# A change to a kernel

A Trainium2 kernel in raw Bass. Each change is traced through the code before it is run; then its result is given, and at the end why.

## The inputs

From the reference program:

~~~python
D_MODEL = 1024
BATCH = 1
SEQ = 512
DEPTH = 1
DEC_BATCH = 8
DEC_SEQ = 4
PAST_LEN = 2048
PAGE_SIZE = 128
HEAD_DIM = 64
ATTN_WIDTH = D_MODEL // 2
ATTN_HEADS = ATTN_WIDTH // HEAD_DIM
SSM_WIDTH = D_MODEL - ATTN_WIDTH
SSM_GROUP_CH = 16
SSM_GROUPS = SSM_WIDTH // SSM_GROUP_CH
SSM_STATE = 64
WINDOWS = (128, 512, 2048)
DILATIONS = (1, 4, 16)
MAX_WINDOW = 2048
N_BUCKETS = 32
MAX_EXACT = 16
BUCKET_MAX_DIST = 2048
N_EXPERT_GROUPS = 4
EXPERTS_PER_GROUP = 4
EXPERT_TOP_K = 2
D_EXPERT = 512
NORM_EPS = 1e-6
DT_MIN = 1e-3
DT_MAX = 1e-1
F32 = jnp.float32
kernel_name = "hymba_dilated_s5_hmoe_step"
~~~

The reference program's inputs, by name, type and shape:

~~~text
x_prompt: float32 [1, 512, 1024]
x_sample: float32 [8, 4, 1024]
c_prompt: float32 [1, 1024]
c_sample: float32 [8, 1024]
cache_k: float32 [1, 8, 2048, 8, 64]
cache_v: float32 [1, 8, 2048, 8, 64]
state_ssm_re: float32 [1, 8, 32, 64]
state_ssm_im: float32 [1, 8, 32, 64]
rel_bias: float32 [32, 8]
ada_w: float32 [1, 1024, 6144]
ada_b: float32 [1, 6144]
norm1_g: float32 [1, 1024]
w_in: float32 [1, 1024, 2048]
ssm_a_re: float32 [1, 32, 64]
ssm_a_im: float32 [1, 32, 64]
ssm_log_dt: float32 [1, 32]
ssm_b_re: float32 [1, 32, 64, 16]
ssm_b_im: float32 [1, 32, 64, 16]
ssm_c_re: float32 [1, 32, 16, 64]
ssm_c_im: float32 [1, 32, 16, 64]
ssm_d: float32 [1, 32, 16]
glu_a: float32 [1, 32, 16, 16]
glu_b: float32 [1, 32, 16, 16]
attn_out_g: float32 [1, 512]
ssm_out_g: float32 [1, 512]
w_out: float32 [1, 1024, 1024]
norm2_g: float32 [1, 1024]
router_g_w: float32 [1, 1024, 4]
router_g_b: float32 [1, 4]
router_e_w: float32 [1, 4, 1024, 4]
router_e_b: float32 [1, 4, 4]
w_gate: float32 [1, 4, 4, 1024, 512]
w_up: float32 [1, 4, 4, 1024, 512]
w_down: float32 [1, 4, 4, 512, 1024]
final_norm_g: float32 [1024]
~~~

## The kernel

This version passes the check below. Parts that the changes do not touch are left out, as marked.

~~~python
from contextlib import ExitStack
import numpy as np
import concourse.bass as bass
from concourse import mybir
F32 = mybir.dt.float32
U32 = mybir.dt.uint32
I32 = mybir.dt.int32
ALU = mybir.AluOpType
ACT = mybir.ActivationFunctionType
AX = mybir.AxisListType
P = 128
D = 1024
KD = D // P
SEQ = 512
NSEQ, TDEC = 8, 4
NS = NSEQ * TDEC
NTOK = SEQ + NS
HALF = NTOK // 2
TW = [P] * (SEQ // P) + [NS]
NT = len(TW)
QT = SEQ // P
HEADS, DH = 8, 64
AW = HEADS * DH
NC = NSEQ + 1
PAST = 2048
WINDOWS, DILATIONS = (128, 512, 2048), (1, 4, 16)
BUCKETS, MAX_EXACT = 32, 16
GRP, GC, ST = 32, 16, 64
STT = GRP * ST // P
# ... lines 30 to 38 left out
CK = len(CROWS)
CB = CK // P
DK = CK + NS
SLOT = 4096
R1 = 4
R2 = 6
N_ADA, N_WIN = 12, 4
IT_ADA, IT_WIN = 0, N_ADA
IT_OH = IT_WIN + N_WIN
# ... lines 48 to 65 left out
def _constants():
# ... lines 67 to 77 left out
    for g in range(2):
        seq = 4 * g + p // 32
        tok = np.arange(NS)
# ... lines 81 to 93 left out
    cols, at = {}, 0
# ... lines 95 to 112 left out
NPAR = _at
# ... lines 114 to 120 left out
def build(nc, I, O):
    ctx = ExitStack()
    with ctx:
        _build(nc, I, O, ctx)
def _build(nc, I, O, ctx):
    B0 = 16512
    def at(name, shape, off, dt=F32):
        assert off % 32 == 0 and B0 + off + 4 * int(np.prod(shape[1:])) <= 229368, name
        return nc.alloc_sbuf_tensor_at(name, shape, dt, offset=B0 + off)
    def sem(name):
        return ctx.enter_context(nc.semaphore(name))
    RING, E, C, SM = 0, 65536, 98304, 98304 + 6656
    HT, QK, V, U = 106496, 123904, 141312, 151552
    TAB, W = 160256, 176640
    ring = [at(f"ring{i}", [P, SLOT], RING + 16384 * i) for i in range(R1)]
    bt = [at("bt_re", [P, STT, P], E), at("bt_im", [P, STT, P], E + 8192)]
    ct = [at("ct_re", [P, STT, 32], E + 16384), at("ct_im", [P, STT, 32], E + 18432)]
    s5_at = [[E + 20480 + 2048 * i for i in range(6)],
             [QK + 2048 * i for i in range(4)] + [V + 2048 * i for i in range(2)]]
    xr, xi, gr, gi, hr, hi = [[at(f"s5_{n}{b}", [P, 4, CH], s5_at[b][i]) for b in range(2)]
                              for i, n in enumerate(("xr", "xi", "gr", "gi", "hr", "hi"))]
    ering = [at(f"ering{i}", [P, SLOT], RING + 16384 * i) for i in range(R2)]
    NCC = CONST.shape[1]
    assert NCC * 4 <= 6656, NCC
    const = at("const", [P, NCC], C)
    def cst(name, rows=P):
        a, b = CCOL[name]
        return const[0:rows, a:b]
    sm_at = [SM]
    def small(name, cols, rows=P, dt=F32):
        t = at(name, [rows, cols], sm_at[0], dt)
        sm_at[0] += (4 * cols + 31) // 32 * 32
        assert sm_at[0] <= HT, name
        return t
    mag, cth, sth = small("mag", 16), small("cth", 16), small("sth", 16)
    ctab33 = small("tab33", 8, BUCKETS + 1)
# ... lines 157 to 159 left out
    ctmp = small("ctmp", 16)
    stat = small("stat", 64)
    dstat = small("dstat", 64)
    rssm = small("rssm", 8)
    nbias = small("nbias", 2 * NS)
# ... lines 165 to 176 stand in the diff
    cosT, sinT = at("cosT", [P, STT, CH], TAB), at("sinT", [P, STT, CH], TAB + 8192)
    xt = at("xt", [P, 2, D], W)
    hb = at("hb", [P, 2, D], W + 8192)
    par = at("par", [P, NPAR], W + 8192)
    bbr, bbi = at("bbr", [P, STT, GC], W + 8192 + 2304), at("bbi", [P, STT, GC], W + 8192 + 3328)
    bt1, bt2 = at("bt1", [P, STT, GC], W + 8192 + 4352), at("bt2", [P, STT, GC], W + 8192 + 5376)
    pr = at("pr", [P, 20, 16], W + 8192 + 6400)
    assert NPAR * 4 <= 2304 and 6400 + 1280 <= 8192
    modP, modS = at("modP", [P, 2, D], W + 16384), at("modS", [NS, 2, D], W + 24576)
    bpad = [at("bpad_re", [P, STT, P], W + 16384), at("bpad_im", [P, STT, P], W + 24576)]
    cT, cE, cS = [at(n, [P, KD, NC], W + 32768 + 288 * i) for i, n in enumerate(("cT", "cE", "cS"))]
# ... lines 188 to 201 left out
    padT = at("padT", [BUCKETS + 1, 4, P], W + 27904)
    x2 = at("x2", [P, NT, D], QK)
    mod3P = at("mod3P", [P, 3, D], QK + 20480)
    mod3S = at("mod3S", [NS, 3, D], TAB)
    xt3 = at("xt3", [P, 2, D], W)
    h2 = at("h2", [P, 2, D], W + 8192)
    pt1, pt2 = at("pt1", [P, 2, D], W + 16384), at("pt2", [P, D], W + 24576)
    rw = at("rw", [P, KD, 20], W + 28672)
    rb = at("rb", [1, 20], W + 29312)
    rt_at = [TAB + 12288]
    def rt(name, shape, dt=F32):
# ... lines 213 to 218 left out
    lg = rt("logits", [P, NT, 20])
    g4a, g4b, g4c = [rt(n, [P, NT, 4]) for n in ("g4a", "g4b", "g4c")]
# ... lines 221 to 248 left out
    fgain = at("fgain", [P, D], QK + 20480)
    yg = at("yg", [P, NT, 2, D], RING)
    fo = at("fo", [P, 2, D], W + 16384)
    ps = nc.alloc_psum_tensor("ps", [P, 8, 512], F32)
    mod_d = nc.dram_tensor("mod_d", [NC, 6 * D], F32).ap()
    g_d = nc.dram_tensor("g_d", [HEADS, 640], F32).ap()
    h2_d = nc.dram_tensor("h2_d", [NTOK, D], F32).ap()
    y_d = nc.dram_tensor("y_d", [NTILE * P, D], F32).ap()
    made = {}
    def s(name):
        if name not in made:
            made[name] = sem("s_" + name)
        return made[name]
    rfull = [sem(f"ring_full{i}") for i in range(R1)]
    efull = [sem(f"ering_full{i}") for i in range(R2)]
    s_x = [sem(f"x_full{i}") for i in range(2)]
    s_modst = [sem(f"mod_stored{i}") for i in range(2)]
# ... lines 266 to 272 left out
    def wait_item(eng, i):
        eng.wait_ge(rfull[i % R1], 16 * (i // R1 + 1))
    def used(eng, i):
        if i < IT_WIN:
            eng.wait_ge(s("ada"), i + 1)
        elif i < IT_OH:
# ... lines 279 to 283 left out
        elif i == IT_OH:
# ... lines 285 to 287 left out
            eng.wait_ge(s("dS") if c < 4 else s("dOp"), 4 * g + c % 4 + 1)
        else:
            eng.wait_ge(s("woS"), NT)
    def tok(j):
        return slice(j * P, j * P + TW[j])
# ... lines 293 to 308 stand in the diff
            r = ring[i % R1]
            if i < IT_WIN:
                c = i - IT_ADA
                dst, src = r[:, :].rearrange("p (k n) -> p k n", k=KD), ada_v[:, :, 512 * c:512 * (c + 1)]
            elif i < IT_OH:
                c = i - IT_WIN
                dst, src = r[:, :].rearrange("p (k n) -> p k n", k=KD), win_v[:, :, 512 * c:512 * (c + 1)]
            elif i == IT_OH:
                dst, src = r[0:BUCKETS + 1, 0:TDEC * DK], I["oh_decode"]
            elif i < IT_WO:
                g, m = divmod(i - IT_KV, 8)
                n = 4 * g + m % 4
                dst, src = r[:, 0:4 * CK], I["cache_v" if m >= 4 else "cache_k"][n]
            else:
                c = i - IT_WO
                dst, src = r[:, :].rearrange("p (k n) -> p k n", k=KD), wo_v[:, :, 512 * c:512 * (c + 1)]
            sp.dma_start(dst, src).then_inc(rfull[i % R1], 16)
        def x_tile(j):
# ... lines 327 to 349 stand in the diff
        sp.wait_ge(s("z"), 24)
        for h in range(HEADS):
            if h == 2:
                item(IT_KV + 2)
                item(IT_KV + 3)
            if h >= 2:
                sp.wait_ge(s("S"), QT * (h - 1))
            sp.dma_start(toep[:, h % 2, :], bass.AP(g_d.tensor, 640 * h, [[1, P], [1, SEQ]]))\
                .then_inc(s_toep[h % 2], 16)
        for i in range(IT_KV + 4, N_ITEMS):
            item(i)
        sp.wait_ge(s("gluo"), QT + 1)
# ... lines 362 to 367 stand in the diff
            sp.dma_start(mod3S[t:NS:TDEC, :, :], mod_d[1:NC, 2 * D:5 * D].rearrange("a (v n) -> a v n", v=3))\
              .then_inc(s("mod3"), 16)
        sp.wait_ge(s("attT"), NT)
        sp.wait_ge(s("ssmst"), 32)
        sp.dma_start(rw[:, :, :], I["router_w"]).then_inc(s("mod3"), 16)
        sp.dma_start(rb[:, :], I["router_b"]).then_inc(s("mod3"), 16)
        for j in range(NT):
            if j >= 2:
                sp.wait_ge(s("x2"), j - 1)
            sp.dma_start(xt3[0:TW[j], j % 2, :], I["x"][tok(j), :]).then_inc(s_x3[j % 2], 16)
        done = (s("egate"), s("eup"), s("ey"))
        def expert(e, u):
            for w, (name, k) in enumerate((("w_gate", KD), ("w_up", KD), ("w_down", FE // P))):
                yield (w, ering[3 * u + w][:, :].rearrange("p (k n) -> p k n", k=k),
                       I[name][bass.ds(e, 1)].rearrange("a (k p) n -> p (a k) n", p=P))
        for u in range(2):
            for w, dst, src in expert(u, u):
# ... lines 385 to 389 left out
                sp.dma_start(dst, src).then_inc(efull[m], 16)
        with sp.Fori(1, NE // 2) as i:
            for u in range(2):
                for w, dst, src in expert(2 * i + u, u):
                    sp.wait_ge(done[w], 2 * i + (u - 1))
                    sp.dma_start(dst, src).then_inc(efull[3 * u + w], 16)
        sp.wait_ge(s("eid"), 1)
        pairs = sp.value_load(npair[0:1, 0:1], min_val=0, max_val=EXTRA // 2)
        with sp.Fori(0, EXTRA // 2) as i:
            with sp.If(pairs > i):
                for u in range(2):
                    e = sp.value_load(eidi[0:1, bass.ds(2 * i + u, 1)], min_val=0, max_val=NE - 1)
                    for w, dst, src in expert(e, u):
                        sp.wait_ge(done[w], 2 * i + (NE + u - 1))
                        sp.dma_start(dst, src).then_inc(efull[3 * u + w], 16)
        sp.wait_ge(s("statest"), 16)
        sp.wait_ge(s("kvst"), 48)
        sp.wait_ge(s("ssmst"), 32)
        for b in range(2):
            sp.wait_ge(s_fst[b], 16 * ((NT - b + 1) // 2))
# ... lines 410 to 439 stand in the diff
        for t in range(TDEC):
            for n in range(4):
                ins = pool.tensor_copy(padT[:, t, 32 * n + t:32 * n + 32:TDEC], ctab33[:, :])
                o(ins)
# ... lines 444 to 447 left out
        for h in range(HEADS):
# ... lines 449 to 456 left out
        pool.dma_start(h0v(gr[0]), I["h0_re"]).then_inc(s("h0"), 16)
        pool.dma_start(h0v(gi[0]), I["h0_im"]).then_inc(s("h0"), 16)
# ... lines 459 to 474 left out
        for n, a in enumerate((hr, hi)):
# ... lines 476 to 478 left out
        pool.wait_ge(s("sq"), NT + 1)
        pool.dma_start(glu[:, 0, :, :], I["glu_a"]).then_inc(s("glul"), 16)
        pool.dma_start(glu[:, 1, :, :], I["glu_b"]).then_inc(s("glul"), 16)
        pool.dma_start(y_d[NE * P:NTILE * P, :], I["zero"].partition_broadcast(EXTRA * P)).then_inc(s("yzero"), 16)
        pool.dma_start(O["ssm_s"], states[:, :]).then_inc(s("statest"), 16)
        pool.wait_ge(s("kvst"), 48)
        for i in range(16):
# ... lines 486 to 488 left out
            cs, sn = cosT[:, tq, :], sinT[:, tq, :]
# ... lines 490 to 513 left out
        for j in range(NT):
            w = TW[j]
# ... lines 516 to 523 left out
            pool.dma_start(h2_d[tok(j), :], h2[0:w, j % 2, :]).then_inc(s_h2st[j % 2], 16)
# ... lines 525 to 543 left out
        for j in range(NT):
            w = TW[j]
# ... lines 546 to 549 left out
        for j in range(NT):
            w = TW[j]
            g2 = mod3P[0:w, 1, :] if j < QT else mod3S[0:w, 0, :]
            pool.wait_ge(s("endld"), 96)
            pool.wait_ge(s("ysum"), j + 1)
            a = yg[0:w, j, 0, :]
            pool.tensor_tensor(a, a, g2, ALU.mult).then_inc(s("ygate"), 1)
    @block.scalar
    def _(act):
# ... lines 559 to 603 stand in the diff
            dst = qkT[:, 4 * kind + c, 0:HALF] if kind < 2 else uT[:, c, 0:HALF]
            f(dst, ps[:, z % 2, 0:HALF], ACT.Copy, scale=DH ** -0.5 if kind == 0 else 1.0).then_inc(s("za"), 1)
        act.wait_ge(s("za"), 12)
        act.wait_ge(s("zd"), 12)
        act.wait_ge(s("ve"), NT)
# ... lines 609 to 611 left out
        for st in range(HEADS * QT):
# ... lines 613 to 618 left out
            f(Sb[:, st % 2, 0:m], ps[:, st % 2, 0:m], ACT.Exp, bias=stat[:, 26 + st % 2:27 + st % 2],
              accum_out=stat[:, 28 + st % 2:29 + st % 2]).then_inc(s("P"), 1)
# ... lines 621 to 623 left out
            f(PTs[:, st % 2, 0:m], ps[:, 2 + st % 2, 0:m], ACT.Copy).then_inc(s("ptr"), 1)
        act.wait_ge(s("att"), HEADS * QT)
        for j in range(QT):
            ins = f((Sb, PTs)[j // 2][:, j % 2, :], att[:, j, :], ACT.Square, accum_out=stat[:, j:j + 1])
        ins.then_inc(s("sq"), 1)
        act.wait_ge(s("rin"), NT + 1)
        f(stat[:, 16:16 + QT], stat[:, 8:8 + QT], ACT.Sqrt).then_inc(s("rt"), 1)
        def gelu_in(n, w):
            act.wait_ge(s("yread"), n + 1)
            f(y2[:, :, 0:w], yd[:, :, 0:w], ACT.Square).then_inc(s("ysq"), 1)
# ... lines 634 to 639 left out
        def dec_exp(g):
            act.wait_ge(s("dSm"), g + 1)
            f(dP[:, :], dP[:, :], ACT.Exp, bias=dstat[:, 4:5], accum_out=dstat[:, 5:6]).then_inc(s("dP"), 1)
# ... lines 643 to 645 left out
            f(dPT[:, 4:7, :], ps[:, 3, 0:3 * P].rearrange("p (a b) -> p a b", a=3), ACT.Copy)
            f(dPT[0:NS, 7, :], ps[0:NS, 3, 3 * P:4 * P], ACT.Copy).then_inc(s("dPta"), 1)
        def wo_a(j):
# ... lines 649 to 652 left out
            f(pt1[0:w, j % 2, :].rearrange("p (a b) -> p a b", a=2), ps[0:w, 0:2, :], ACT.Copy).then_inc(s("woa"), 1)
# ... lines 654 to 665 left out
        f(ps[0:NS, 5, :], att[0:NS, QT, :], ACT.Square, accum_out=stat[0:NS, QT:NT]).then_inc(s("sq"), 1)
        act.wait_ge(s("rin"), NT + 2)
        f(stat[0:NS, 16 + QT:16 + NT], stat[0:NS, 8 + QT:8 + NT], ACT.Sqrt).then_inc(s("rt"), 1)
        gelu_gate(4, CH)
        act.wait_ge(s("ssin"), 1)
        f(dstat[:, 24:24 + NT], dstat[:, 16:16 + NT], ACT.Sqrt).then_inc(s("ssrt"), 1)
        for j in range(NT):
# ... lines 673 to 675 left out
            if j >= 2:
                act.wait_ge(s("hTp"), 2 * (NT + j - 1))
                act.wait_ge(s_h2st[j % 2], 16 * (j // 2))
            f(h2[0:w, j % 2, :], x2[0:w, j, :], ACT.Square,
              accum_out=stat[0:w, j:j + 1]).then_inc(s("sq"), 1)
            act.wait_ge(s("rin"), NT + 3 + j)
            f(stat[0:w, 16 + j:17 + j], stat[0:w, 8 + j:9 + j], ACT.Sqrt).then_inc(s("rt"), 1)
            act.wait_ge(s("hTp"), 2 * (NT + j) + 1)
            f(h2T[:, 0:4, tok(j)], ps[:, 6, 0:4 * w].rearrange("p (a b) -> p a b", a=4), ACT.Copy)\
                .then_inc(s("hTa"), 1)
        act.wait_ge(s("h"), 2 * NT)
        act.wait_ge(s("x2"), NT)
        act.dma_start(mod3P[:, 1, :], mod_d[0:1, 5 * D:6 * D].partition_broadcast(P)).then_inc(s("endld"), 16)
        for t in range(TDEC):
            act.dma_start(mod3S[t:NS:TDEC, 0, :], mod_d[1:NC, 5 * D:6 * D]).then_inc(s("endld"), 16)
        act.dma_start(fgain[:, :], I["final_g"].partition_broadcast(P)).then_inc(s("endld"), 16)
# ... lines 692 to 695 left out
        def rows(t, u):
            act.wait_ge(s("xgp"), t + 1)
            f(xgT[:, u, 0:4, :], ps[:, 4, :].rearrange("p (a b) -> p a b", a=4), ACT.Copy).then_inc(s("xga"), 1)
# ... lines 699 to 701 left out
        def hidden(t, u):
            act.wait_ge(s("aTp"), t + 1)
            f(aT[:, u, :, :], ps[:, u, :].rearrange("p (a b) -> p a b", a=4), ACT.Copy).then_inc(s("aTe"), 1)
        def finish(t, u, dst, waity):
# ... lines 706 to 708 left out
            f(ysb[:, u, 0:512], ps[:, 6, :], ACT.Copy).then_inc(s("eya"), 1)
            act.wait_ge(s("eya"), t + 1)
            act.wait_ge(s("eyd"), t + 1)
            act.dma_start(dst, ysb[:, u, :]).then_inc(s_yst[u], 16)
# ... lines 713 to 723 left out
        with act.Fori(1, NE // 2 - 1) as i:
            for u in (1, 0):
# ... lines 726 to 728 left out
                rows(2 * i + (3 - u), 1 - u)
# ... lines 730 to 738 left out
        with act.Fori(0, EXTRA // 2) as i:
            with act.If(pairs > i):
                rows(2 * i + NE, 0)
                gate(2 * i + NE, 0)
                rows(2 * i + (NE + 1), 1)
# ... lines 744 to 750 left out
        for n in range(NT + 2):
            if n < NT:
                j, w = n, TW[n]
                act.wait_ge(s_yg[j], 32)
                f(yg[0:w, j, 0, :], yg[0:w, j, 0, :], ACT.Copy, scale=w1[0:w, j:j + 1]).then_inc(s("yw"), 1)
# ... lines 756 to 758 left out
            w = TW[j]
            act.wait_ge(s("x3"), j + 1)
            f(ps[0:w, 0:2, :], x2[0:w, j, :].rearrange("p (a b) -> p a b", a=2), ACT.Square,
              accum_out=stat[0:w, j:j + 1]).then_inc(s("sq"), 1)
            act.wait_ge(s("rin"), 2 * NT + 3 + j)
            f(stat[0:w, 16 + j:17 + j], stat[0:w, 8 + j:9 + j], ACT.Sqrt).then_inc(s("rt"), 1)
            act.wait_ge(s("fo"), j + 1)
            act.dma_start(O["y"][tok(j), :], fo[0:w, j % 2, :]).then_inc(s_fst[j % 2], 16)
    @block.vector
    def _(dve):
        o = Order(dve, s("dve_order"))
        v = nc.vector
# ... lines 771 to 777 stand in the diff
        o(ts_(lam_re, pa("a_re"), -1e-4, None, ALU.min))
        dve.wait_ge(s("dt"), 1)
        tt_(q_(2), lam_re, dt, ALU.mult).then_inc(s("magin"), 1)
        o(tt_(q_(3), lam_im, dt, ALU.mult))
        big = float(3 << 22)
        c1 = 6.28125
        o(ts_(q_(7), q_(3), 1.0 / (2 * np.pi), big, ALU.mult, ALU.add))
        o(ts_(q_(7), q_(7), -big, None, ALU.add))
# ... lines 786 to 795 stand in the diff
        o(ts_(cth[:, :], q_(8), -2.0, 1.0, ALU.mult, ALU.add))
        dve.wait_ge(s("mag"), 1)
        o(tt_(q_(9), mag[:, :], cth[:, :], ALU.mult))
        o(tt_(q_(10), mag[:, :], sth[:, :], ALU.mult))
        o(ts_(q_(11), q_(9), -1.0, None, ALU.add))
# ... lines 801 to 803 left out
        o(v.reciprocal(q_(12), q_(12)))
# ... lines 805 to 812 left out
        crb = q_(13).unsqueeze(2).broadcast_to([P, STT, GC])
        cib = q_(14).unsqueeze(2).broadcast_to([P, STT, GC])
# ... lines 815 to 820 left out
        tt_(bbi[:, :, :], bt1[:, :, :], bt2[:, :, :], ALU.add).then_inc(s("bbar"), 1)
        o(v.tensor_copy(gains[:, :], par[:, PC["dskip"][0]:PC["ssmg"][1]]))
        o(ts_(gains[:, 8:12], gains[:, 8:12], 0.25, None, ALU.mult))
        o(ts_(ct[1][:, :, :], ct[1][:, :, :], -1.0, None, ALU.mult))
# ... lines 825 to 830 left out
        while m < CH:
# ... lines 832 to 844 left out
            o(ts_(sm_, s2, 2.0, None, ALU.mult))
            m *= 2
        dve.sem_inc(s("tables"), 1)
        dve.wait_ge(s("gp"), 1)
        v.tensor_copy(gsb[:, :], ps[0:HEADS, 6:8, :].rearrange("p a b -> p (a b)")[:, 0:640]).then_inc(s("gsb"), 1)
        def rstd(j, w, width, n):
            dve.wait_ge(s("sq"), n)
            ts_(stat[0:w, 8 + j:9 + j], stat[0:w, j:j + 1], 1.0 / width, EPS, ALU.mult, ALU.add).then_inc(s("rin"), 1)
            dve.wait_ge(s("rt"), n)
            o(v.reciprocal(stat[0:w, 56 + j:57 + j], stat[0:w, 16 + j:17 + j]))
        dve.wait_ge(s("bpad"), 1)
        for j in range(NT):
            w = TW[j]
            rstd(j, w, D, j + 1)
            dve.wait_ge(s("modld"), 80)
            if j >= 2:
                dve.wait_ge(s("hTp"), 2 * (j - 1))
# ... lines 862 to 868 stand in the diff
        def z_half(z):
            kind, c = divmod(z, 4)
            dve.wait_ge(s("z"), 2 * z + 2)
            dst = qkT[:, 4 * kind + c, HALF:NTOK] if kind < 2 else uT[:, c, HALF:NTOK]
            ts_(dst, ps[:, 6 + z % 2, 0:HALF], DH ** -0.5 if kind == 0 else 1.0, None, ALU.mult).then_inc(s("zd"), 1)
        for z in range(8):
            z_half(z)
        for j in range(NT):
            w = TW[j]
# ... lines 878 to 880 left out
            z_half(z)
        dve.wait_ge(s("dbp"), 1)
        o(v.tensor_copy(dbias[:, :], ps[:, 2:4, :].rearrange("p a b -> p (a b)")[:, 0:DK]))
        for g in range(2):
# ... lines 885 to 890 stand in the diff
        def row_max(st):
            h, qt = divmod(st, QT)
            b, m = st % 2, P * (qt + 1)
            dve.wait_ge(s("S"), st + 1)
            o(v.tensor_reduce(stat[:, 24 + b:25 + b], ps[:, b, 0:m], AX.X, ALU.max))
            ts_(stat[:, 26 + b:27 + b], stat[:, 24 + b:25 + b], -1.0, None, ALU.mult).then_inc(s("sm"), 1)
        def head_out(st):
# ... lines 898 to 900 left out
            v.reciprocal(stat[:, 30 + b:31 + b], stat[:, 28 + b:29 + b]).then_inc(s("rd"), 1)
            dve.wait_ge(s("rd"), st + 1)
            dve.wait_ge(s("pv"), st + 1)
            ts_(att[:, qt, DH * h:DH * (h + 1)], ps[:, 4 + qt, DH * h:DH * (h + 1)], stat[:, 30 + b:31 + b], None,
# ... lines 905 to 910 left out
        def att_out(j):
            w = TW[j]
            bank = 2 + j % 2 if j < QT else 5
            dve.wait_ge(s("attT"), j + 1)
            tt_(mixT[:, 0:4, tok(j)], ps[:, bank, 0:4 * w].rearrange("p (a b) -> p a b", a=4),
                gains[:, 4:8].unsqueeze(2).broadcast_to([P, 4, w]), ALU.mult).then_inc(s("attTe"), 1)
        def turn_in(i):
            q, b = i % 4, i % 2
            cs, sn = cosT[:, 4 * q:4 * q + 4, :], sinT[:, 4 * q:4 * q + 4, :]
# ... lines 920 to 925 left out
            tt_(xr[b][:, :, :], bre, cs, ALU.mult)
            tt_(ta[:, :, :], bim, sn, ALU.mult)
            tt_(xi[b][:, :, :], bim, cs, ALU.mult)
# ... lines 929 to 976 left out
        def dec_softmax(g):
# ... lines 978 to 988 left out
            ts_(dstat[:, 4:5], dstat[:, 2:3], -1.0, None, ALU.mult).then_inc(s("dSm"), 1)
# ... lines 990 to 1001 left out
        dve.wait_ge(s("sq"), NT + 1)
        ts_(stat[:, 8:8 + QT], stat[:, 0:QT], 1.0 / AW, EPS, ALU.mult, ALU.add).then_inc(s("rin"), 1)
        for i in range(16):
# ... lines 1005 to 1018 left out
            if i == 0:
                dve.wait_ge(s("rt"), NT + 1)
                o(v.reciprocal(stat[:, 56:56 + QT], stat[:, 16:16 + QT]))
                for j in range(QT):
                    ts_(att[:, j, :], att[:, j, :], stat[:, 56 + j:57 + j], None, ALU.mult).then_inc(s("attn"), 1)
# ... lines 1024 to 1043 left out
        ts_(att[0:NS, QT, :], att[0:NS, QT, :], stat[0:NS, 56 + QT:57 + QT], None, ALU.mult).then_inc(s("attn"), 1)
# ... lines 1045 to 1048 left out
        ts_(dstat[:, 16:16 + NT], dstat[:, 8:8 + NT], 1.0 / (D - AW), EPS, ALU.mult, ALU.add).then_inc(s("ssin"), 1)
# ... lines 1050 to 1060 left out
        for j in range(NT):
# ... lines 1062 to 1067 left out
            dve.wait_ge(s("hTp"), 2 * (NT + j) + 2)
# ... lines 1069 to 1109 left out
        o(v.tensor_tensor_scan(xb[:, :], cst("ones")[:, 0:NE], nx[:, :], 0.0, ALU.mult, ALU.add))
# ... lines 1111 to 1149 left out
        def rows(t, u):
# ... lines 1151 to 1168 left out
        for t in (1, 2):
            u = t % 2
            hidden(t, u)
            rows(t + 1, 1 - u)
            finish(t - 1, 1 - u, None)
        with dve.Fori(1, NE // 2 - 1) as i:
            for u in (1, 0):
                hidden(2 * i + (2 - u), u)
                rows(2 * i + (3 - u), 1 - u)
# ... lines 1178 to 1183 left out
        with dve.Fori(0, EXTRA // 2) as i:
            with dve.If(pairs > i):
                for u in range(2):
                    rows(2 * i + (NE + u), u)
# ... lines 1188 to 1192 left out
        for n in range(NT + 2):
            if n < NT:
                j, w = n, TW[n]
# ... lines 1196 to 1198 left out
            if 1 <= n <= NT:
                j, w = n - 1, TW[n - 1]
                dve.wait_ge(s("ygate"), j + 1)
                tt_(x2[0:w, j, :], x2[0:w, j, :], yg[0:w, j, 0, :], ALU.add).then_inc(s("x3"), 1)
            if n >= 2:
                j, w = n - 2, TW[n - 2]
                rstd(j, w, D, 2 * NT + 3 + j)
                if j >= 2:
                    dve.wait_ge(s_fst[j % 2], 16 * (j // 2))
                stt(out=fo[0:w, j % 2, :], in0=x2[0:w, j, :], scalar=stat[0:w, 56 + j:57 + j], in1=fgain[0:w, :],
                    op0=ALU.mult, op1=ALU.mult).then_inc(s("fo"), 1)
    @block.tensor
    def _(pe):
        t_ = nc.tensor
        mm = t_.matmul
        ident = cst("ident")
# ... lines 1215 to 1245 stand in the diff
                pe.wait_ge(s("hTa"), j - 1)
                pe.wait_ge(s("hTd"), j - 1)
            for half in range(2):
                for c in range(4):
# ... lines 1250 to 1255 stand in the diff
        pe.wait_ge(s("gsb"), 1)
        pe.wait_ge(s("sq"), NT)
        zi = 0
        for it in range(N_WIN):
            i = IT_WIN + it
            wait_item(pe, i)
            r = ring[i % R1]
            if it == 2:
                for j in range(NT):
                    w = TW[j]
                    if j >= 2:
                        pe.wait_ge(s("ve"), j - 1)
                    for k in range(KD):
                        ins = mm(ps[0:w, 2 + j % 2, :], hT[:, k, tok(j)], r[:, 512 * k:512 * (k + 1)],
                                 start=k == 0, stop=k == KD - 1)
                    ins.then_inc(s("v"), 1)
                continue
            for c in range(4):
# ... lines 1274 to 1276 left out
                for n, out in enumerate((ps[:, zi % 2, 0:HALF], ps[:, 6 + zi % 2, 0:HALF])):
                    cols = slice(HALF * n, HALF * (n + 1))
                    for k in range(KD):
                        ins = mm(out, r[:, 512 * k + P * c:512 * k + P * (c + 1)], hT[:, k, cols],
                                 start=k == 0, stop=k == KD - 1)
                    ins.then_inc(s("z"), 1)
                zi += 1
        wait_item(pe, IT_OH)
        pe.wait_ge(s("padt"), 1)
        pe.wait_ge(s("ve"), NT)
        r = ring[IT_OH % R1]
        for b, (c0, c1) in enumerate(((0, 512), (512, DK))):
            for t in range(TDEC):
                ins = mm(ps[:, 2 + b, 0:c1 - c0], padT[:, t, :], r[0:BUCKETS + 1, DK * t + c0:DK * t + c1],
# ... lines 1291 to 1294 left out
        for n in range(2):
            for t in range(STT):
                ins = mm(ps[:, 5 + n, NS * t:NS * (t + 1)], bt[n][:, t, :], uT[:, t // 4, SEQ:NTOK],
# ... lines 1298 to 1301 left out
        def scores(st):
            h, qt = divmod(st, QT)
            rows = slice(64 * (h % 2), 64 * (h % 2) + 64)
# ... lines 1305 to 1346 left out
        def dec_item(m):
# ... lines 1348 to 1350 left out
            rows = slice(32 * n4, 32 * n4 + 32)
# ... lines 1352 to 1375 left out
        def dec_probs_t(g):
# ... lines 1377 to 1379 left out
            tr(ps[0:NS, 3, 3 * P:4 * P], dP[:, CK:DK]).then_inc(s("dPt"), 1)
# ... lines 1381 to 1412 left out
        for t in range(STT):
            r_, q = t % 4, t // 4
# ... lines 1415 to 1439 left out
        def wo(j, half):
            w = TW[j]
            if j:
                pe.wait_ge((s("woa"), s("wog"))[half], j)
# ... lines 1444 to 1449 left out
            ins.then_inc((s("woA"), s("woS"))[half], 1)
# ... lines 1451 to 1463 left out
        def h2_t(j):
            w = TW[j]
            pe.wait_ge(s("h"), NT + j + 1)
            if j:
                pe.wait_ge(s("hTa"), NT + j)
                pe.wait_ge(s("hTd"), NT + j)
            for half in range(2):
# ... lines 1471 to 1473 left out
                ins.then_inc(s("hTp"), 1)
        def logits(j):
            w = TW[j]
            pe.wait_ge(s("hTa"), NT + j + 1)
# ... lines 1478 to 1584 left out
def kernel(**inputs):
# ... lines 1586 to 1600 left out
    par = [state(x["ssm_a_re"][0]), state(x["ssm_a_im"][0]),
# ... lines 1602 to 1606 left out
    A = {
        "zero": np.zeros(D, np.float32),
        "const": CONST,
        "par": np.concatenate(par, axis=1),
        "cT": c_all.reshape(NC, KD, P).transpose(2, 1, 0),
        "tab33": np.concatenate([x["rel_bias"], np.ones((1, HEADS), np.float32)]),
        "oh_prompt": OH_PROMPT, "oh_decode": OH_DECODE,
        "ct_re": blocks(x["ssm_c_re"][0].transpose(0, 2, 1), 2).transpose(1, 0, 2),
# ... lines 1615 to 1621 stand in the diff
        "cache_k": ck.reshape(NSEQ, CK, 4, P).transpose(0, 3, 2, 1).reshape(NSEQ, P, 4 * CK),
        "cache_v": cv.reshape(NSEQ, CB, P, AW).transpose(0, 2, 1, 3).reshape(NSEQ, P, CB * AW),
        "h0_re": state(x["state_ssm_re"][0].transpose(1, 2, 0)), "h0_im": state(x["state_ssm_im"][0].transpose(1, 2, 0)),
        "router_w": np.concatenate([x["router_g_w"][0], x["router_e_w"][0].transpose(1, 0, 2).reshape(D, NE)], axis=1)
        .reshape(KD, P, NG + NE).transpose(1, 0, 2),
        "router_b": np.concatenate([x["router_g_b"][0], x["router_e_b"][0].reshape(-1)])[None, :],
        "w_gate": x["w_gate"][0].reshape(NE, D, FE), "w_up": x["w_up"][0].reshape(NE, D, FE),
        "w_down": x["w_down"][0].reshape(NE, FE, D),
    }
    A = {k: np.ascontiguousarray(a) for k, a in A.items()}
    I = {k: nc.dram_tensor("in_" + k, a.shape, mybir.dt.from_np(a.dtype), kind="ExternalInput").ap()
         for k, a in A.items()}
    shapes = {"y": (NTOK, D), "kT": (AW, NTOK), "v": (NTOK, AW), "ssm_p": (P, 2, STT), "ssm_s": (P, 2 * STT * NSEQ)}
    O = {k: nc.dram_tensor("out_" + k, shp, F32, kind="ExternalOutput").ap() for k, shp in shapes.items()}
    build(nc, I, O)
    r = run_bass_kernel_spmd(nc, [{"in_" + k: a for k, a in A.items()}], core_ids=[0]).results[0]
    y, kT, v, sp, ss = (np.asarray(r["out_" + k]) for k in ("y", "kT", "v", "ssm_p", "ssm_s"))
    k = kT.T
    heads = lambda a, lead: np.ascontiguousarray(a.reshape(lead + (HEADS, DH)))
    sp = sp.transpose(1, 2, 0).reshape(2, 1, 1, GRP, ST)
    ss = ss.reshape(P, 2, STT, NSEQ).transpose(1, 3, 2, 0).reshape(2, 1, NSEQ, GRP, ST)
    c = np.ascontiguousarray
    return (c(y[:SEQ].reshape(1, SEQ, D)), c(y[SEQ:].reshape(NSEQ, TDEC, D)),
# ... lines 1645 to 1647 left out
~~~

## The check

Each version is built for the chip and then run in the instruction-level simulator with its race detector on. The run must end, and the outputs must be finite and agree with the reference within bounds. A version can fail by a data race, a semaphore race, a deadlock, NaN or inf, wrong values, a read of memory that it has not written, or a refusal by the build. The simulator fills memory that was never written with NaN and refuses most reads of bytes that still belong to an earlier tile. The race detector takes semaphore waits and drains, with what follows from them, as order. Queue order serves between TensorE's matmuls and transposes, except in the row-tile case below; on another engine it does not order a compute instruction's write after an earlier compute instruction's read, whatever the distance. It also counts as data races, when nothing orders them, two engines on one PSUM bank and 32-partition quadrant, reads included; two matmuls from different row tiles of one tiling mode into one bank and quadrant; and two Pool instructions in which different Q7 cores both read or both write the same 16 partitions, the cores being counted from each operand's start partition. A wait on an engine's compute instruction covers its earlier compute instructions. Most reads of SBUF or PSUM bytes last written under another tensor's name are refused, padding included.

## Change 1, to the kernel above

~~~diff
--- before.py
+++ after.py
@@ -165,12 +165,12 @@
     hT = at("hT", [P, KD, NTOK], HT)
     mixT = at("mixT", [P, KD, NTOK], HT)
     h2T = at("h2T", [P, KD, NTOK], HT)
-    modsb = at("modsb", [NC, 2, 512], HT)
-    ohp = at("oh_prompt", [BUCKETS + 1, 640], HT + 4096)
-    gsb = at("gsb", [HEADS, 640], HT + 8192)
+    modsb = at("modsb", [NC, 2, 512], E + 20480)
+    ohp = at("oh_prompt", [BUCKETS + 1, 640], E + 24576)
+    gsb = at("gsb", [HEADS, 640], E + 27136)
     toep = at("toeplitz", [P, 2, SEQ], HT)
     qkT = at("qkT", [P, 8, NTOK], QK)
-    adab = at("adab", [1, 6 * D], QK)
+    adab = at("adab", [NC, 6 * D], QK)
     vrow = at("vrow", [P, NT, AW], V)
     uT = at("uT", [P, 4, NTOK], U)
     ngain = at("ngain", [NC, 2, D], U)
@@ -293,16 +293,18 @@
     block = ctx.enter_context(nc.Block())
     @block.sync
     def _(sp):
-        for dst, srcd in ((const[:, :], I["const"]), (par[:, :], I["par"]), (cT[:, :, :], I["cT"]),
+        ada_v = I["ada_w"].rearrange("(k p) n -> p k n", p=P)
+        win_v = I["w_in"].rearrange("(k p) n -> p k n", p=P)
+        wo_v = I["w_out"].rearrange("(k p) n -> p k n", p=P)
+        sp.dma_start(cT[:, :, :], I["cT"]).then_inc(s("cld"), 16)
+        sp.dma_start(ring[0][:, :].rearrange("p (k n) -> p k n", k=KD), ada_v[:, :, 0:512]).then_inc(rfull[0], 16)
+        for dst, srcd in ((par[:, :], I["par"]), (const[:, :], I["const"]),
                           (ctab33[:, :], I["tab33"]), (ohp[:, :], I["oh_prompt"]),
                           (ct[0][:, :, :], I["ct_re"]), (ct[1][:, :, :], I["ct_im"]),
-                          (adab[:, :], I["ada_b"]),
+                          (adab[:, :], I["ada_b"].partition_broadcast(NC)),
                           (ngain[:, 0, :], I["norm1_g"].partition_broadcast(NC)),
                           (ngain[:, 1, :], I["norm2_g"].partition_broadcast(NC))):
             sp.dma_start(dst, srcd).then_inc(s("init"), 16)
-        ada_v = I["ada_w"].rearrange("(k p) n -> p k n", p=P)
-        win_v = I["w_in"].rearrange("(k p) n -> p k n", p=P)
-        wo_v = I["w_out"].rearrange("(k p) n -> p k n", p=P)
         def item(i):
             if i >= R1:
                 used(sp, i - R1)
@@ -327,23 +329,25 @@
             if j >= 2:
                 sp.wait_ge(s("h"), j - 1)
             sp.dma_start(xt[0:TW[j], j % 2, :], I["x"][tok(j), :]).then_inc(s_x[j % 2], 16)
-        for i in range(8):
+        for i in range(1, 8):
             item(i)
         sp.wait_ge(s("tables"), 1)
         for j in range(2):
             x_tile(j)
-        for i in range(8, IT_OH):
-            item(i)
         for b in range(2):
-            sp.wait_ge(s_modst[b], 16 * N_ADA // 2)
+            sp.wait_ge(s_modst[b], 32)
         sp.wait_ge(s("btT"), 8)
         sp.dma_start(modP[:, :, :], mod_d[0:1, 0:2 * D].rearrange("a (v n) -> (a v) n", v=2)
                      .partition_broadcast(P)).then_inc(s("modld"), 16)
         for t in range(TDEC):
             sp.dma_start(modS[t:NS:TDEC, :, :], mod_d[1:NC, 0:2 * D].rearrange("a (v n) -> a v n", v=2))\
               .then_inc(s("modld"), 16)
+        item(8)
         for j in range(2, NT):
+            item(7 + j)
             x_tile(j)
+        for i in range(7 + NT, IT_OH):
+            item(i)
         for i in range(IT_OH, IT_KV + 2):
             item(i)
         sp.wait_ge(s("gst"), 16)
@@ -362,6 +366,8 @@
         sp.wait_ge(s("dOp"), NSEQ)
         sp.wait_ge(s("attS"), 1)
         sp.wait_ge(s("kvst"), 48)
+        for b in range(2):
+            sp.wait_ge(s_modst[b], 16 * N_ADA // 2)
         sp.dma_start(mod3P[:, :, :], mod_d[0:1, 2 * D:5 * D].rearrange("a (v n) -> (a v) n", v=3)
                      .partition_broadcast(P)).then_inc(s("mod3"), 16)
         for t in range(TDEC):
@@ -410,30 +416,36 @@
     @block.gpsimd
     def _(pool):
         o = Order(pool, s("pool_order"))
-        pool.wait_ge(s("init"), 160)
         for b in range(2):
             o(pool.memset(bpad[b][:, :, :], 0.0))
+        pool.wait_ge(s("init"), 144)
+        def mod_chunk(c):
+            pool.wait_ge(s("adae"), c + 1)
+            m = modsb[:, c % 2, :]
+            ins = pool.tensor_tensor(m, m, adab[:, 512 * c:512 * (c + 1)], ALU.add)
+            if c in (2, 3, 8, 9):
+                o(ins)
+                ins = pool.tensor_tensor(m, m, ngain[:, c // 6, 512 * (c % 2):512 * (c % 2) + 512], ALU.mult)
+            ins.then_inc(s("modg"), 1)
+        pool.wait_ge(s("bbar"), 1)
         for half in range(2):
             for r in range(4):
                 for b, src in enumerate((bbr, bbi)):
-                    if half == 0 and r == 0 and b == 0:
-                        pool.wait_ge(s("bbar"), 1)
                     rows = slice(64 * half, 64 * half + 64)
                     c0 = 32 * r + GC * half
-                    ins = pool.tensor_copy(bpad[b][rows, r::4, c0:c0 + GC], src[rows, r::4, :])
-                    o(ins)
+                    o(pool.tensor_copy(bpad[b][rows, r::4, c0:c0 + GC], src[rows, r::4, :]))
         pool.sem_inc(s("bpad"), 1)
-        for n, c in enumerate((2, 3, 8, 9)):
-            pool.wait_ge(s("adae"), c + 1)
-            m = modsb[:, c % 2, :]
-            gn = ngain[:, c // 6, 512 * (c % 2):512 * (c % 2) + 512]
-            pool.tensor_tensor(m, m, gn, ALU.mult).then_inc(s("modg"), 1)
+        for c in range(5):
+            mod_chunk(c)
         pool.wait_ge(s("modld"), 80)
         for j in range(NT):
             w = TW[j]
             pool.wait_ge(s("hA"), j + 1)
             sh = modP[:, 0, :] if j < QT else modS[:, 0, :]
             pool.tensor_tensor(hb[0:w, j % 2, :], hb[0:w, j % 2, :], sh, ALU.add).then_inc(s("h"), 1)
+            mod_chunk(5 + j)
+        for c in range(5 + NT, N_ADA):
+            mod_chunk(c)
         pool.wait_ge(s("hTp"), 2 * NT)
         pool.wait_ge(s("h"), NT)
         o(pool.memset(padT[:, :, :], 0.0))
@@ -559,45 +571,48 @@
         o = Order(act, s("act_order"))
         def f(out, in_, func, **kw):
             return nc.scalar.activation(out, in_, func, **kw)
-        act.wait_ge(s("init"), 160)
+        act.wait_ge(s("cld"), 16)
         f(cE[:, :, :], cT[:, :, :], ACT.Exp, scale=-1.0).then_inc(s("cexp"), 1)
+        act.wait_ge(s("init"), 144)
         f(pr[:, 1, :], par[:, PC["log_dt"][0]:PC["log_dt"][1]], ACT.Exp).then_inc(s("dt"), 1)
         act.wait_ge(s("magin"), 1)
         f(mag[:, :], pr[:, 2, :], ACT.Exp).then_inc(s("mag"), 1)
         act.wait_ge(s("phr"), 1)
         f(pr[:, 5, :], pr[:, 4, :], ACT.Sin).then_inc(s("sin"), 1)
         f(pr[:, 6, :], pr[:, 4, :], ACT.Sin, scale=0.5).then_inc(s("sin"), 1)
-        for c in range(N_ADA):
+        def mod_chunk(c):
             act.wait_ge(s("ada"), c + 1)
             if c >= 2:
                 act.wait_ge(s_modst[c % 2], 16 * (c // 2))
-            scale_row = c in (2, 3, 8, 9)
-            f(modsb[:, c % 2, :], ps[0:NC, c % 2, :], ACT.Copy, bias=1.0 if scale_row else 0.0)\
+            f(modsb[:, c % 2, :], ps[0:NC, c % 2, :], ACT.Copy, bias=1.0 if c in (2, 3, 8, 9) else 0.0)\
                 .then_inc(s("adae"), 1)
-            if scale_row:
-                act.wait_ge(s("modg"), {2: 1, 3: 2, 8: 3, 9: 4}[c])
-            else:
-                act.wait_ge(s("adae"), c + 1)
+            act.wait_ge(s("modg"), c + 1)
             act.dma_start(mod_d[:, 512 * c:512 * (c + 1)], modsb[:, c % 2, :]).then_inc(s_modst[c % 2], 16)
-            if c == 3:
-                for n in range(8):
-                    act.wait_ge(s("btT"), n + 1)
-                    b, q = n // 4, n % 4
-                    f(bt[b][:, 4 * q:4 * q + 4, :], ps[:, 2 + n % 2, :].rearrange("p (a b) -> p a b", a=4), ACT.Copy)\
-                        .then_inc(s("btTe"), 1)
+        for c in range(4):
+            mod_chunk(c)
+        for n in range(8):
+            act.wait_ge(s("btT"), n + 1)
+            b, q = n // 4, n % 4
+            f(bt[b][:, 4 * q:4 * q + 4, :], ps[:, 2 + n % 2, :].rearrange("p (a b) -> p a b", a=4), ACT.Copy)\
+                .then_inc(s("btTe"), 1)
         act.wait_ge(s("gsb"), 1)
         act.dma_start(g_d, gsb[:, :]).then_inc(s("gst"), 16)
-        for j in range(NT):
-            w = TW[j]
-            act.wait_ge(s_x[j % 2], 16 * (j // 2 + 1))
-            f(ps[0:w, 6:8, :], xt[0:w, j % 2, :].rearrange("p (a b) -> p a b", a=2), ACT.Square,
-              accum_out=stat[0:w, j:j + 1]).then_inc(s("sq"), 1)
-            act.wait_ge(s("rin"), j + 1)
-            f(stat[0:w, 16 + j:17 + j], stat[0:w, 8 + j:9 + j], ACT.Sqrt).then_inc(s("rt"), 1)
-            act.wait_ge(s("hTp"), 2 * j + 1)
-            act.wait_ge(s("gst"), 16)
-            f(hT[:, 0:4, tok(j)], ps[:, 2 + 2 * (j % 2), 0:4 * w].rearrange("p (a b) -> p a b", a=4), ACT.Copy)\
-                .then_inc(s("hTa"), 1)
+        for c in range(4, N_ADA):
+            j = c - 4
+            if j < NT:
+                w = TW[j]
+                act.wait_ge(s_x[j % 2], 16 * (j // 2 + 1))
+                f(ps[0:w, 6:8, :], xt[0:w, j % 2, :].rearrange("p (a b) -> p a b", a=2), ACT.Square,
+                  accum_out=stat[0:w, j:j + 1]).then_inc(s("sq"), 1)
+                act.wait_ge(s("rin"), j + 1)
+                f(stat[0:w, 16 + j:17 + j], stat[0:w, 8 + j:9 + j], ACT.Sqrt).then_inc(s("rt"), 1)
+            mod_chunk(c)
+            j = c - 5
+            if 0 <= j < NT:
+                w = TW[j]
+                act.wait_ge(s("hTp"), 2 * j + 1)
+                f(hT[:, 0:4, tok(j)], ps[:, 2 + 2 * (j % 2), 0:4 * w].rearrange("p (a b) -> p a b", a=4), ACT.Copy)\
+                    .then_inc(s("hTa"), 1)
         for z in range(12):
             kind, c = divmod(z, 4)
             act.wait_ge(s("z"), 2 * z + 1)
@@ -771,7 +786,11 @@
         tt_, ts_, stt = v.tensor_tensor, v.tensor_scalar, v.scalar_tensor_tensor
         o(v.memset(stat[:, :], 1.0))
         o(v.memset(dstat[:, :], 1.0))
-        dve.wait_ge(s("init"), 160)
+        dve.wait_ge(s("cexp"), 1)
+        o(ts_(cE[:, :, :], cE[:, :, :], 1.0, None, ALU.add))
+        o(v.reciprocal(cE[:, :, :], cE[:, :, :]))
+        tt_(cS[:, :, :], cT[:, :, :], cE[:, :, :], ALU.mult).then_inc(s("cs"), 1)
+        dve.wait_ge(s("init"), 144)
         pa = lambda n: par[:, PC[n][0]:PC[n][1]]
         q_ = lambda i: pr[:, i, :]
         lam_re, lam_im, dt = q_(0), pa("a_im"), q_(1)
@@ -786,10 +805,6 @@
         o(stt(out=q_(4), in0=q_(7), scalar=-c1, in1=q_(3), op0=ALU.mult, op1=ALU.add))
         o(stt(out=q_(4), in0=q_(7), scalar=-(2 * np.pi - c1), in1=q_(4), op0=ALU.mult, op1=ALU.add))
         ts_(q_(4), q_(4), 3.1415925, -3.1415925, ALU.min, ALU.max).then_inc(s("phr"), 1)
-        dve.wait_ge(s("cexp"), 1)
-        o(ts_(cE[:, :, :], cE[:, :, :], 1.0, None, ALU.add))
-        o(v.reciprocal(cE[:, :, :], cE[:, :, :]))
-        tt_(cS[:, :, :], cT[:, :, :], cE[:, :, :], ALU.mult).then_inc(s("cs"), 1)
         dve.wait_ge(s("sin"), 2)
         o(v.tensor_copy(sth[:, :], q_(5)))
         o(tt_(q_(8), q_(6), q_(6), ALU.mult))
@@ -862,7 +877,6 @@
             A = modP[:, 1, :] if j < QT else modS[:, 1, :]
             stt(out=hb[0:w, j % 2, :], in0=xt[0:w, j % 2, :], scalar=stat[0:w, 56 + j:57 + j], in1=A,
                 op0=ALU.mult, op1=ALU.mult).then_inc(s("hA"), 1)
-            dve.wait_ge(s("gst"), 16)
             dve.wait_ge(s("hTp"), 2 * j + 2)
             v.tensor_copy(hT[:, 4:8, tok(j)], ps[:, 3 + 2 * (j % 2), 0:4 * w].rearrange("p (a b) -> p a b", a=4))\
                 .then_inc(s("hTd"), 1)
@@ -885,6 +899,9 @@
             o(tt_(nbias[:, NS * g:NS * g + NS], dbias[:, CK:DK], cst("newmask")[:, NS * g:NS * g + NS], ALU.add))
         dve.sem_inc(s("dbias"), 1)
         dve.wait_ge(s("buSp"), 1)
+        dve.wait_ge(s("gst"), 16)
+        for b in range(2):
+            dve.wait_ge(s_modst[b], 16 * N_ADA // 2)
         v.tensor_copy(xr[0][:, :, :].rearrange("p a b -> p (a b)"), ps[:, 5, :])
         v.tensor_copy(xi[0][:, :, :].rearrange("p a b -> p (a b)"), ps[:, 6, :]).then_inc(s("buS"), 1)
         NST = HEADS * QT
@@ -1215,31 +1232,15 @@
         def tr(out, in_):
             n = in_.shape[0]
             return mm(out, lhsT=in_, rhs=ident[0:n, 0:n], start=True, stop=True, is_transpose=True)
-        pe.wait_ge(s("init"), 160)
-        mm(ps[0:HEADS, 6, :], ctab33[:, :], ohp[:, 0:512], start=True, stop=True)
-        mm(ps[0:HEADS, 7, 0:128], ctab33[:, :], ohp[:, 512:640], start=True, stop=True).then_inc(s("gp"), 1)
-        pe.wait_ge(s("cs"), 1)
-        for c in range(N_ADA):
+        def ada(c):
             if c >= 2:
                 pe.wait_ge(s("adae"), c - 1)
-            out = ps[0:NC, c % 2, :]
-            mm(out, cst("ones", 1)[:, 0:NC], adab[:, 512 * c:512 * (c + 1)], start=True, stop=False)
             wait_item(pe, IT_ADA + c)
             r = ring[(IT_ADA + c) % R1]
             for k in range(KD):
-                ins = mm(out, cS[:, k, :], r[:, 512 * k:512 * (k + 1)], start=False, stop=k == KD - 1)
+                ins = mm(ps[0:NC, c % 2, :], cS[:, k, :], r[:, 512 * k:512 * (k + 1)], start=k == 0, stop=k == KD - 1)
             ins.then_inc(s("ada"), 1)
-            if c == 3:
-                pe.wait_ge(s("bpad"), 1)
-                for n in range(8):
-                    b, q = n // 4, n % 4
-                    if n >= 2:
-                        pe.wait_ge(s("btTe"), n - 1)
-                    for r_ in range(4):
-                        ins = tr(ps[:, 2 + n % 2, P * r_:P * (r_ + 1)], bpad[b][:, 4 * q + r_, :])
-                    ins.then_inc(s("btT"), 1)
-        pe.wait_ge(s("btTe"), 8)
-        for j in range(NT):
+        def h_t(j):
             w = TW[j]
             pe.wait_ge(s("h"), j + 1)
             if j >= 2:
@@ -1250,6 +1251,29 @@
                     k = 4 * half + c
                     ins = tr(ps[:, 2 + 2 * (j % 2) + half, w * c:w * (c + 1)], hb[0:w, j % 2, P * k:P * (k + 1)])
                 ins.then_inc(s("hTp"), 1)
+        pe.wait_ge(s("cs"), 1)
+        ada(0)
+        ada(1)
+        pe.wait_ge(s("init"), 144)
+        mm(ps[0:HEADS, 6, :], ctab33[:, :], ohp[:, 0:512], start=True, stop=True)
+        mm(ps[0:HEADS, 7, 0:128], ctab33[:, :], ohp[:, 512:640], start=True, stop=True).then_inc(s("gp"), 1)
+        ada(2)
+        ada(3)
+        pe.wait_ge(s("bpad"), 1)
+        for n in range(8):
+            b, q = n // 4, n % 4
+            if n >= 2:
+                pe.wait_ge(s("btTe"), n - 1)
+            for r_ in range(4):
+                ins = tr(ps[:, 2 + n % 2, P * r_:P * (r_ + 1)], bpad[b][:, 4 * q + r_, :])
+            ins.then_inc(s("btT"), 1)
+        ada(4)
+        pe.wait_ge(s("btTe"), 8)
+        for j in range(NT):
+            ada(5 + j)
+            h_t(j)
+        for c in range(5 + NT, N_ADA):
+            ada(c)
         pe.wait_ge(s("hTa"), NT)
         pe.wait_ge(s("hTd"), NT)
         pe.wait_ge(s("adae"), N_ADA)
@@ -1615,7 +1639,7 @@
         "ct_im": blocks(x["ssm_c_im"][0].transpose(0, 2, 1), 2).transpose(1, 0, 2),
         "glu_a": blocks(x["glu_a"][0], 8).transpose(1, 0, 2),
         "glu_b": blocks(x["glu_b"][0], 8).transpose(1, 0, 2),
-        "ada_w": x["ada_w"][0], "ada_b": x["ada_b"],
+        "ada_w": x["ada_w"][0], "ada_b": x["ada_b"][0],
         "norm1_g": x["norm1_g"][0], "norm2_g": x["norm2_g"][0], "final_g": x["final_norm_g"],
         "w_in": x["w_in"][0], "w_out": x["w_out"][0],
         "x": np.concatenate([x["x_prompt"][0], x["x_sample"].reshape(NS, D)]),
~~~

### Trace

1. Hunks in order.
- a. `modsb`, `ohp`, `gsb` move from HT to E+20480, E+24576, E+27136; `adab` grows from 1 to NC=9 partitions.
- b. SP: `cT` gets its own semaphore `cld`; item 0 is issued by hand on `rfull[0]`; `init` has 9 DMAs; `ada_b` is broadcast.
- c. SP: items 1..7; `s_modst` wait lowered to 32; items 8..15 interleave with `x_tile`.
- d. SP: full `s_modst` wait before the `mod3P` loads.
- e. Pool: memsets come before `init`; `mod_chunk` adds `adab`; `modg` counts every chunk.
- f. ACT: `cld` wait; `mod_chunk` interleaves with the token loop; the `gst` wait is dropped.
- g. DVE: the `cS` chain moves first; the `gst` wait moves from the `hT` copy to the `xr[0]`/`xi[0]` copies, with `s_modst` waits.
- h. PE: bias matmul removed, `start=k == 0`; `ada`, `h_t` interleave.
- i. Host: `ada_b` becomes 1-D.

2. Counts. The `init` list is par, const, tab33, ohp, ct_re, ct_im, adab, two ngain: 9×16 = 144, the new wait value. `16 * N_ADA // 2` = 96, six stores per slot. `rfull[0]` gets 16 from the hand-issued item 0, and `wait_item(pe, 0)` asks 16. NT = 5, IT_OH = 16: SP issues 0, 1..7, 8, then 9, 10, 11, then 12..15, each once. Can the wait `s_modst >= 32` be met by a later store? Chunk 4's store follows `act.wait_ge(s_modst[0], 32)`, so the first two stores have landed.

3. Layout. `modsb` is 4096 B: E+20480..24576. `ohp` is 2560 B: ..27136. `gsb` is 2560 B: ..29696, below C = E+32768. These overlay `s5_at[0]`: xr0 20480, xi0 22528, gr0 24576, gi0 26624, hr0 28672..30720. `xr[0]`/`xi[0]` overlay `modsb`, and DVE's new `s_modst >= 96` waits close that. `gr[0]`, `gi[0]` overlay `ohp` and `gsb`, written by Pool's `h0` DMAs. The waits before those DMAs are left out and are not judged. `adab` keeps 24576 B per partition from QK, read by Pool through chunk 11. `qkT` writes follow `z`, after `pe.wait_ge(s("adae"), N_ADA)`. ACT's `qkT` writes follow its `modg >= 12` wait. DVE's `z_half(0)` needs `z >= 2`, which follows `adae >= 12`, and that follows ACT's `modg >= 11` only.

4. Following that gap: Pool chunk 11 reads `adab[:, 5632:6144]`, bytes QK+22528..24576, which lie at V+5120..7168 (V = QK+17408), in `vrow`, not `qkT` (17408 B). `vrow` is written after `v`, at `it == 2`, behind eight z groups. The wait lines inside the `c` loop (1274 to 1276) are left out. Bank reuse at `zi >= 2` involves ACT's copies, which follow `modg >= 12`, but that link is not printed. Chunk 9 reads `ngain` at U; `modg >= 10` precedes `adae` 12, ahead of every `uT` write.

5. Early chunks, cycle check. ACT `mod_chunk(0)` waits `modg >= 1`. Pool reaches chunk 0 after `bbar` and the bpad copies. `bbar` needs dt, mag, sin, all issued by ACT before its chunks. PE: ada(0), ada(1), gp, ada(2) needs `adae >= 1`, ada(3) needs `adae >= 2`. Chunks 0..3 flow. PE transposes bpad, ACT copies (`btTe`), then waits `gsb`, which DVE gives after `tables` and `gp`. PE ada(4) needs `adae >= 3` and item 4, which needs `ada >= 1`: met.

6. Token loop by hand. SP items 4..7 need `ada` 1..4; then `tables`, x0, x1, `s_modst` 32/32, `btT` 8, the `modld` loads.
- ACT c=4: Square x0, rin, Sqrt, chunk 4 (`ada` 5, `modg` 5). Pool's `range(5)` covers it before `modld`.
- DVE j=0: `hA` 1, waits `hTp >= 2`. Pool j=0: `h` 1, chunk 5 waits `adae >= 6`.
- PE: ada(5), h_t(0) needs `h >= 1`: `hTp` 2.
- ACT c=5: Square x1, `rin >= 2` needs DVE rstd(1), after its `hTp >= 2` copy. PE's ada(5) needs only `adae >= 4`, so it proceeds. Chunk 5, `modg` 6, `hTa` 1.
- SP: item 8 needs `ada` 5; item 9 needs `ada` 6; x_tile(2) needs `h >= 1`; item 10 needs `ada` 7; x_tile(3) needs `h >= 2`; item 11 needs `ada` 8; x_tile(4) needs `h >= 3`.
- ACT c=6: x2 is available; `rin >= 3` needs `hTp >= 4`: PE ada(6) (`adae >= 5`), h_t(1) (`h >= 2`, Pool after chunk 5, `hA` 2). Met.
- c=7: x3 follows item 10, `ada` 7 given. `hTp >= 6`: ada(7), h_t(2) with `hTa >= 1`. Met.
- c=8: x4 follows item 11, `ada` 8 given. ada(8) has item 8, h_t(3) needs `hTa >= 2` from c=6.
- c=9: ada(9), h_t(4) with `hTa >= 3`; `hTa` 5. Chunks 10, 11 finish; items 12..15 need `ada` 9..12.
No cycle forms.

7. Moved DVE chain. `o(v.memset(dstat...))` precedes it; `cT` is covered through `cexp` from `cld`. PE ada(0) reads only `cS` and the ring. `ident` is read after `init`. Do the early bpad memsets collide with an init DMA? bpad is W+16384..32768, `par` lies below, `cT` starts at W+32768: disjoint.

8. PSUM. ada uses banks 0/1 behind `adae >= c - 1`; `start=k == 0` opens the group. h_t uses banks 2..5 behind `btTe` 8. ACT's Square writes banks 6:8 after its `gsb` wait, which follows DVE's read and PE's gp matmuls. Each engine meets a bank in turn.

9. Pool operands. `m` and `adab` are SBUF, 9 partitions from 0, so Q7 core 0 throughout. The add and multiply are joined by `o(ins)`. ACT's rewrite of a slot follows `s_modst`, which follows `modg`. Values: psum + 1 + bias, times gain, equal to the old order; `c // 6` and `c % 2` are unchanged. The 1-D `ada_b` broadcast gives [9, 6144], matching `adab`.

10. New neighbours: SP's `modP`/`modS` loads over bpad follow `btT` 8; x loads into `xt` are as before. `hb` overlays `par`, `bbr`, `pr`; DVE's `bpad` wait and ACT's pr reads (`sin`, `mag`) precede it. ACT Square j rewrites banks 6:8 after the earlier Square, covered by its `rin` wait, which follows `sq`. `xt` reload waits `h`, behind `hA`, `rt`. Pool's chunk after the `hb` add touches other bytes. With `gsb` out of HT, the dropped `gst` waits no longer guard `hT`. `mod_d` columns 2D:5D are read behind the new 96 waits; ACT's later 5D:6D reads follow `x2`, downstream of `mod3`.

11. Weighing. No deadlock, count mismatch or illegal operand shows in the printed lines. The riskiest new access is DVE's write of `xr[0]`/`xi[0]` over `modsb`, closed by `dve.wait_ge(s_modst[b], 16 * N_ADA // 2)`. Open remain the `h0` DMAs into `gr[0]` and `gi[0]` and the `vrow` write against chunk 11's `adab` read, whose deciding lines are left out; a data race there is the leading alternative. The forecast is a pass.

Verdict before the run: it passes the check (chance of passing: 66 in 100).

### Result

The version passed the check.

## Why change 1 passed

A near version failed with a data race:

~~~text
RaceCondition: Single-core race (core 0)
WRITE(s5_xr0_57) without proper synchronization with prior op READ(modsb_93) that updates mod_stored0 to 96, but this WRITE only waited on mod_stored0 >= 80. The prior op is SDMA packets on HWDGE queue of Activation (qActDynamicHW) engines 0,1,2,3,4,5,6,7,8 (#11 on engine 0).
Prior Instruction I-1294 : ACT DMACopy wait:S[s_modg]>=11 out=[dt.float32@mod_d_set+5120:[[6144, 9], [1, 512]]] in=[dt.float32@modsb_93_set:[[1024, 9], [1, 512]]] queue=qActDynamicHW mode=Copy oob_is_err=True cce_op=AluOpType.bypass single_packet=False ant_dge_precooked=True  update:S[mod_stored0]+=16
[cut]
~~~

From that version to this one:

~~~diff
--- before.py
+++ after.py
@@ -900,4 +900,7 @@
         dve.sem_inc(s("dbias"), 1)
         dve.wait_ge(s("buSp"), 1)
+        dve.wait_ge(s("gst"), 16)
+        for b in range(2):
+            dve.wait_ge(s_modst[b], 16 * N_ADA // 2)
         v.tensor_copy(xr[0][:, :, :].rearrange("p a b -> p (a b)"), ps[:, 5, :])
         v.tensor_copy(xi[0][:, :, :].rearrange("p a b -> p (a b)"), ps[:, 6, :]).then_inc(s("buS"), 1)
~~~

Moving `modsb` to E+20480 puts its 4096 bytes under `xr[0]` (E+20480) and `xi[0]` (E+22528). The ACT-queue stores `mod_d[:, 512 * c:512 * (c + 1)] <- modsb[:, c % 2, :]` read those bytes, and the last two, chunks 10 and 11, are issued late, after ACT's last `hT` copy of the token loop.

The rule comes from the Trainium skill, "DMA: Bandwidth & Descriptors": only the full completion count on a DMA's semaphore says that the transfer is done. ACT's later compute instructions do not carry it unless a wait, ACT's own or another engine's passed on to ACT, has shown ACT that the transfer is done.

The near version lacked `dve.wait_ge(s_modst[b], 16 * N_ADA // 2)`. Its message names I-1294, the store with `s_modg >= 11` to `mod_d` offset 5120, which is chunk 10, slot 0, the sixth store, raising `mod_stored0` to 96. DVE's write of `s5_xr0` inherited only 80: `act.wait_ge(s_modst[0], 16 * (10 // 2))`, likely passed on through `adae`, PE and `buSp`. The added wait asks 96 on both slots, so chunk 11's read under `xi[0]` is covered too (not run separately).

In the kernel before the change `modsb` lay at HT, apart from `xr[0]`, so no such wait was needed. The `gst` wait in the same hunk concerns `gsb` (E+27136), which these two copies do not touch; the message does not test it. On a chip the missing wait could corrupt `mod_d` columns 5120..6143 (not run).

The trace in hindsight. The forecast was right. Step 3 decided it: it laid `modsb` over `xr[0]`/`xi[0]` and closed the overlap with the 96 waits, the pair the near version's message names. Step 1c overstates in "items 8..15 interleave with `x_tile`": items 12..15 follow the last `x_tile`, as step 2's order shows. Step 3's "`gr[0]`, `gi[0]` overlay `ohp` and `gsb`" is true but incomplete: `hr[0]` (28672..30720) also overlays `gsb` (27136..29696) by 1024 bytes and was not checked. Steps 3 and 4 rested on left-out lines for the `h0` DMAs and for `vrow` against chunk 11's `adab` read; the pass settles both, and `hr[0]`, for the race detector only. Step 10's "`x2`, downstream of `mod3`" also rested on left-out lines.

To carry over. When a staging buffer that a DMA stores from is moved onto bytes that another tensor writes later, check that the first such write waits for the store semaphore's final count on every slot. A slot-reuse wait inherited from the issuing engine stops one store short.
